# A change to a kernel

A Trainium2 kernel in Tile for eight cores. Each change is traced through the code before it is run; then its result is given, and at the end why.

## The inputs

From the reference program:

~~~python
D_MODEL = 1024
BATCH = 1
SEQ = 256
DEPTH = 2
D_MIX = D_MODEL
SB_WIDTH = D_MIX // 2
CONV_WIDTH = D_MIX - SB_WIDTH
SB_HEAD_DIM = 64
SB_HEADS = SB_WIDTH // SB_HEAD_DIM
CONV_K = 3
Q_BLOCK = 128
D_FF = 7 * D_MODEL // 2
N_EXPERTS = 8
TOP_K = 2
D_PLE = 256
N_DENSE = (DEPTH + 1) // 2
N_MOE = DEPTH // 2
D_IN_PROJ = 3 * SB_WIDTH + 3 * CONV_WIDTH
EPS = 1e-6
kernel_name = "hybrid_stickbreak_shortconv_moe_ple"
_drawn_inputs = setup_float32
def setup_float32(seed: int = 0) -> dict:
    key = jax.random.key(0)
    ks = jax.random.split(key, 24)
    def nrm(k, shape, scale):
        return jax.random.normal(k, shape, jnp.float32) * scale
    def gain(k, shape):
        return 1.0 + 0.02 * jax.random.normal(k, shape, jnp.float32)
    return {
        "x": nrm(ks[0], (BATCH, SEQ, D_MODEL), 1.0),
        "p": nrm(ks[1], (DEPTH, BATCH, SEQ, D_PLE), 1.0),
        "mix_norm_g": gain(ks[2], (DEPTH, D_MODEL)),
        "w_in": nrm(ks[3], (DEPTH, D_MODEL, D_IN_PROJ), D_MODEL ** -0.5),
        "q_norm_g": gain(ks[4], (DEPTH, SB_HEAD_DIM)),
        "k_norm_g": gain(ks[5], (DEPTH, SB_HEAD_DIM)),
        "conv_w": nrm(ks[6], (DEPTH, CONV_K, CONV_WIDTH), CONV_K ** -0.5),
        "conv_b": nrm(ks[7], (DEPTH, CONV_WIDTH), 0.02),
        "attn_out_g": gain(ks[8], (DEPTH, SB_WIDTH)),
        "conv_out_g": gain(ks[9], (DEPTH, CONV_WIDTH)),
        "w_o": nrm(ks[10], (DEPTH, D_MIX, D_MODEL), D_MIX ** -0.5),
        "ffn_norm_g": gain(ks[11], (DEPTH, D_MODEL)),
        "dense_w1": nrm(ks[12], (N_DENSE, D_MODEL, D_FF), D_MODEL ** -0.5),
        "dense_w3": nrm(ks[13], (N_DENSE, D_MODEL, D_FF), D_MODEL ** -0.5),
        "dense_w2": nrm(ks[14], (N_DENSE, D_FF, D_MODEL), D_FF ** -0.5),
        "router_w": nrm(ks[15], (N_MOE, D_MODEL, N_EXPERTS), D_MODEL ** -0.5),
        "moe_w1": nrm(ks[16], (N_MOE, N_EXPERTS, D_MODEL, D_FF), D_MODEL ** -0.5),
        "moe_w3": nrm(ks[17], (N_MOE, N_EXPERTS, D_MODEL, D_FF), D_MODEL ** -0.5),
        "moe_w2": nrm(ks[18], (N_MOE, N_EXPERTS, D_FF, D_MODEL), D_FF ** -0.5),
        "ple_norm_g": gain(ks[19], (DEPTH, D_MODEL)),
        "ple_gate_w": nrm(ks[20], (DEPTH, D_MODEL, D_MODEL), D_MODEL ** -0.5),
        "ple_proj_w": nrm(ks[21], (DEPTH, D_PLE, D_MODEL), D_PLE ** -0.5),
    }
def setup_float32(seed=0):
    import zlib
    import numpy as np
    out = dict(_drawn_inputs(seed))
    spreads = {}
    factors = {'q_norm_g': 3.925,
     'k_norm_g': 7.594,
     'attn_out_g': 2.98,
     'conv_out_g': 2.71,
     'ple_norm_g': 29.512,
     'ffn_norm_g': 3.111}
    for name, (base, spread) in spreads.items():
        noise = np.random.default_rng([zlib.crc32(name.encode()), seed]).standard_normal(out[name].shape)
        drawn = base * np.exp(spread * noise) if base else spread * noise
        out[name] = __import__('jax').numpy.asarray(drawn.astype(out[name].dtype))
    for name, factor in factors.items():
        out[name] = (out[name] * factor).astype(out[name].dtype)
    return out
def setup_inputs():
    return {k: jnp.asarray(v).astype(jnp.bfloat16) for k, v in setup_float32(0).items()}
~~~

## The kernel

This version passes the check below. Parts that the changes do not touch are left out, as marked.

~~~python
from concourse import mybir
import concourse.bass as bass
AX = ("core_a", "core_b", "hbm")
BF = mybir.dt.bfloat16
F16 = mybir.dt.float16
F32 = mybir.dt.float32
U32 = mybir.dt.uint32
AF = mybir.ActivationFunctionType
# ... lines 9 to 15 stand in the diff
        "conv_w": (None, None, AX),
        "conv_b": (None, AX),
        "dense_w1": (None, None, AX),
        "dense_w3": (None, None, AX),
        "dense_w2": (None, AX, None),
        "router_w": (None, AX, None),
        "moe_w1": (None, AX, None, None),
# ... lines 23 to 27 left out
def kernel(tc, ins, outs):
    nc = tc.nc
    V, S, T, P = nc.vector, nc.scalar, nc.tensor, nc.gpsimd
    from contextlib import ExitStack
    with ExitStack() as es:
        cst = es.enter_context(tc.sbuf_pool(name="cst", bufs=1))
        tmp = es.enter_context(tc.sbuf_pool(name="tmp", bufs=1))
        ring = es.enter_context(tc.sbuf_pool(name="ring", bufs=NR))
        early_es = ExitStack()
        early = early_es.enter_context(tc.sbuf_pool(name="early", bufs=1))
        psp = es.enter_context(tc.psum_pool(name="psp", bufs=2))
        def pA(shape=(128, 512), dt=F32):
            return psp.tile(list(shape), dt, name="pA")
        def pB(shape=(128, 512), dt=F32):
            return psp.tile(list(shape), dt, name="pB")
        def pS(shape=(128, 512), dt=F32):
            return psp.tile(list(shape), dt, name="pS")
        def pW(shape=(128, 512), dt=F32):
            return psp.tile(list(shape), dt, name="pW")
        SYNC = mybir.DependencyInfo(mybir.DependencyClass.Sync, mybir.DependencyReason.DATA)
        NOSYNC = mybir.DependencyInfo(mybir.DependencyClass.NoSync, mybir.DependencyReason.DATA)
        def table(name, after=()):
            t = S.preload_act_table_set(name)
            for a in after:
                tc.add_manual_dep(t.ins, a.ins.name, NOSYNC, reason="table")
            es.enter_context(tc.issue_after(t.ins))
        ET = mybir.EngineType
        es.enter_context(tc.manual_schedule(engines={ET.PE, ET.Activation, ET.DVE}))
        table("natural_log_exp_and_others")
        mxd = cst.tile([128, 2, 8, 128], F16, name="mxd")
        h1d = cst.tile([128, 2, 8, 128], F16, name="h1d")
        ffd = cst.tile([128, 2, 8, 128], F16, name="ffd")
# ... lines 60 to 71 stand in the diff
        semi = [0]
        def exchange(dst, src, **kw):
            s = cc.sems[semi[0]]
            semi[0] += 1
            inc = cc.remote_dma_broadcast_einops(dst, src, remote_sem=s, **kw)
            cc.wait_inc(s, inc, acquire=[dst])
        def allgather(dst, src):
            exchange(dst, src, repeat="R p f -> S p R f")
        def alltoall(dst, src):
            exchange(dst, src, rearrange="R p S f -> S p R f")
        pend = []
        mark_t = cst.tile([128, 1], F32, name="mark_t")
        def window(n):
            if not n:
                return
            trig = cc.last_trigger
            m = P.memset(mark_t[:], 0.0)
            tc.add_manual_dep(m.ins, trig.ins.name, NOSYNC, reason="window")
            for _ in range(n):
                if pend:
                    i = pend.pop(0)()
                    tc.add_manual_dep(i.ins, m.ins.name, SYNC, reason="window")
        pid_v = nc.vector.partition_id()
        G = cst.tile([72, 128], BF, name="G")
        V.memset(G[:], 0.0)
        xt = early.tile([128, 2, 1024], BF, name="xt")
        xr = ins["x"][0].rearrange("(b p) d -> p b d", p=128)
        L = nc.sync.dma_start
        D2 = P.dma_start
        L(out=xt[:, 0, :], in_=xr[:, 0, :])
# ... lines 102 to 108 stand in the diff
                (lambda slot=slot, seg=seg: L(out=win[l][:, :, slot, :], in_=v[:, :, seg, bass.ds(pid_sp * 64, 64)]))
                for slot, seg in ((0, 0), (1, 3), (2, 1), (3, 4), (4, 2), (5, 5))
            ]
        for f in win_loads(0):
            f()
        xo = early.tile([128, 2, 128], BF, name="xo")
        L(out=xo[:], in_=xr[:, :, bass.ds(pid_sp * 128, 128)])
        D2(out=G[64:66, 0:64], in_=ins["q_norm_g"][:, :])
        D2(out=G[66:68, 0:64], in_=ins["k_norm_g"][:, :])
        D2(out=G[64:70, 64:128], in_=ins["conv_w"].rearrange("l i c -> (l i) c"))
        D2(out=G[70:72, 64:128], in_=ins["conv_b"][:, :])
        D2(out=G[48:64, 0:64], in_=ins["attn_out_g"].rearrange("l (r p) -> (l r) p", p=64))
# ... lines 121 to 128 stand in the diff
                lambda: L(out=wo[l][64:128], in_=ins["w_o"][l, 512:1024].rearrange("(r p) n -> p r n", p=64)),
            ]
        def gw_loads(l):
            return [lambda: L(out=gw[l][:], in_=ins["ple_gate_w"][l].rearrange("(j p) n -> p j n", p=128))]
        for f in wo_loads(0):
            f()
        dw1 = ring.tile([128, 4096], BF, name="wk")
        dw3 = ring.tile([128, 4096], BF, name="wk")
        dw2 = ring.tile([128, 4096], BF, name="wk")
        w1v = dw1[:, 0:3584].rearrange("p (j f) -> p j f", j=8)
        w3v = dw3[:, 0:3584].rearrange("p (j f) -> p j f", j=8)
        w2v = dw2[0:112].rearrange("p (k n) -> p k n", k=4)
        for t, nm in ((w1v, "dense_w1"), (w3v, "dense_w3")):
            v = ins[nm][0].rearrange("(j p) f -> p j f", p=128)
            for hh in range(2):
                L(out=t[:, hh * 4 : hh * 4 + 4], in_=v[:, hh * 4 : hh * 4 + 4])
        v = ins["dense_w2"][0].rearrange("(k p) n -> p k n", p=112)
        L(out=w2v[:, 0:2], in_=v[:, 0:2])
# ... lines 147 to 154 stand in the diff
            return [
# ... lines 156 to 168 stand in the diff
                    i = ins[nm][0, 0, g * 512 : g * 512 + 512].rearrange("(k p) n -> p k n", p=128)[:, hh * 2 : hh * 2 + 2]
                else:
                    o = t[:].rearrange("p (j f) -> p j f", j=8)[:, hh * 4 : hh * 4 + 4]
                    i = ins[nm][0, 0].rearrange("(j p) f -> p j f", p=128)[:, hh * 4 : hh * 4 + 4, g * 512 : g * 512 + 512]
                return L(out=o, in_=i)
            return go
        pend += [moe_load(nm, g, hh) for g in range(7) for nm in ("moe_w1", "moe_w3", "moe_w2") for hh in range(2)]
        d = cst.tile([128, 128], F32, name="d")
        P.iota(d[:], [[1, 128]], base=0, channel_multiplier=-1, allow_small_or_imprecise_dtypes=True)
        idb = cst.tile([128, 128], BF, name="idb")
        V.tensor_scalar(out=idb[:], in0=d[:], scalar1=0.0, scalar2=None, op0=ALU.is_equal)
        onb = cst.tile([128, 128], BF, name="onb")
        V.memset(onb[:], 1.0)
        epsc = cst.tile([128, 1], F32, name="epsc")
        V.memset(epsc[:], EPS)
# ... lines 184 to 189 stand in the diff
        xT = early.tile([128, 2, 8, 128], F16, name="xT")
        sqx = tmp.tile([128, 2, 8, 128], BF, name="sq")
        for b in range(2):
            for h in range(2):
                hs = slice(h * 4, h * 4 + 4)
                ps = (pA if b == 0 else pB)((128, 4, 128), BF)
                for j in range(h * 4, h * 4 + 4):
# ... lines 197 to 202 stand in the diff
        P.tensor_scalar(out=idf[:], in0=d[:], scalar1=0.0, scalar2=None, op0=ALU.is_equal)
        trin = cst.tile([128, 128], F32, name="trin")
        P.tensor_scalar(out=trin[:], in0=d[:], scalar1=0.0, scalar2=-1.0, op0=ALU.is_le, op1=ALU.mult)
        ngm = cst.tile([128, 2, 128], BF, name="ngm")
        P.memset(ngm[:, 0], 0.0)
        P.tensor_scalar(out=ngm[:, 1], in0=d[:], scalar1=0.0, scalar2=-1e30, op0=ALU.is_le, op1=ALU.mult)
        tris = cst.tile([128, 128], BF, name="tris")
        P.tensor_scalar(out=tris[:], in0=d[:], scalar1=0.0, scalar2=None, op0=ALU.is_gt)
        ng32 = cst.tile([128, 128], F32, name="ng32")
        P.memset(ng32[:], -1.0)
        obd = cst.tile([128, 128], BF, name="obd")
# ... lines 214 to 219 stand in the diff
        P.iota(ioc[:], [[1, C]], base=0, channel_multiplier=0, allow_small_or_imprecise_dtypes=True)
        gown = cst.tile([128, 1], F32, name="gown")
        def gains():
            gps = pS((128, 72), BF)
            T.transpose(gps[:], G[:], idb[0:72, 0:72])
# ... lines 225 to 230 stand in the diff
        def scale_win(l, js):
            for j in js:
                w = win[l][:, j].rearrange("p s n -> p (s n)")
                V.tensor_scalar(out=w.bitcast(F16), in0=w, scalar1=GT[:, l * 8 + j : l * 8 + j + 1], scalar2=None, op0=ALU.mult)
        def squares(src, b):
            sq = sqt[0]
            V.tensor_tensor(out=sq[:, b, 0:3], in0=src[:, b, 0:3], in1=src[:, b, 0:3], op=ALU.mult)
            S.activation(sq[:, b, 5:8], src[:, b, 5:8], AF.Square)
            V.tensor_tensor(out=sq[:, b, 3:5], in0=src[:, b, 3:5], in1=src[:, b, 3:5], op=ALU.mult)
        sqt = [None]
        def new_sq():
            sqt[0] = tmp.tile([128, 2, 8, 128], BF, name="sq")
            return sqt[0]
        JS = (0, 1, 2, 5, 6, 7, 3, 4)
        def warm(n, ps=None):
            if ps is None:
                ps = pW((128, 128))
            for _ in range(n):
                T.matmul(ps[:, 0:128], onb[:], onb[:], start=True, stop=True)
        def colsum(ps, sq, b, ones):
            for i, j in enumerate(JS):
                T.matmul(ps, ones, sq[:, b, j], start=(i == 0), stop=(i == 7))
        def rsq(out, in_, scale, lnt=None):
            t = out if lnt is None else lnt
# ... lines 255 to 267 stand in the diff
        lo = slice(0, 64)
        def mix(l, hT, sq, hooks):
            w = win[l]
            for b in range(2):
                if sq is None:
                    sq = new_sq()
                if l:
                    squares(hT, b)
            def hook(name):
                for f in hooks.get(name, ()):
                    f()
# ... lines 279 to 281 left out
            pq = [pA((128, 2, 128)) for b in range(2)]
            ssq = [pS((128, 128)) for b in range(2)]
            scr = pW((128, 128))
            p3 = pW((128, 2, 128))
            sqk, v1, lnr, r, r2, pk, rq, qn, kn, z, aa, nn, ww = ([None, None] for _ in range(13))
            def proj(b, m):
# ... lines 288 to 331 stand in the diff
                    for m in range(2):
# ... lines 333 to 391 stand in the diff
            V.tensor_tensor(out=pay[hi], in0=t3, in1=p3[hi], op=ALU.mult)
            attend(0)
            allgather(mxd[:, 0], pay[:, 0])
            warm(6, scr)
            attend(1)
            allgather(mxd[:, 1], pay[:, 1])
            hook("end")
            warm(24, scr)
        def wo_stage(l, hooks):
            sq = new_sq()
# ... lines 402 to 410 stand in the diff
                f()
            for b in range(2):
                colsum(s[b][:], sq, b, obd[:])
                rsq(r[:, b], s[b][:], 1.0 / 512, lnt[:, b])
            warm(10, scr)
            for b in range(2):
                for h in range(2):
                    V.tensor_tensor(out=ms[:, b, h * 4 : h * 4 + 4], in0=mxd[:, b, h * 4 : h * 4 + 4], in1=r[:, b].unsqueeze(1).broadcast_to([128, 4, 128]), op=ALU.mult)
                for j in range(8):
                    T.matmul(o[b][:], wo[l][:, j, :].bitcast(F16), ms[:, b, j], start=(j == 0), stop=(j == 7))
            return o
        def ffn0(hooks):
            hT = h1d
            sq = new_sq()
            for b in range(2):
                squares(hT, b)
# ... lines 427 to 466 stand in the diff
                S.copy(pay[:, b, 4:8], o[b * 2 + 1][:])
                alltoall(ffd[:, b], pay[:, b])
        def ple_pT(l):
            ps = pS((128, 2, 2, 128), BF)
# ... lines 471 to 480 stand in the diff
            ps = pS((128, 2, 128))
# ... lines 482 to 487 stand in the diff
            sqx,
            {
                "gains": [gains],
                "dve_a": [lambda: scale_rows(wo[0], 48, range(4))],
                "pe_a": [],
# ... lines 493 to 499 stand in the diff
            V.tensor_tensor(out=pay[:, b], in0=o[b][:], in1=hres[0][:, b], op=ALU.add)
            allgather(h1d[:, b], pay[:, b])
        scale_rows(w3v, 16, range(5, 8))
        h1 = cst.tile([128, 2, 128], F32, name="h1r")
        hx = hres[0]
        oo = o
# ... lines 506 to 525 stand in the diff
                T.matmul(ps[b][:], idh[:], ffd[:, b, j], start=(j == 0), stop=(j == 7))
            V.tensor_tensor(out=pay[:, b], in0=ps[b][:], in1=h1[:, b], op=ALU.add)
# ... lines 528 to 534 stand in the diff
        ssq = pS((128, 2, 128))
        for b in range(2):
            squares(h2d, b)
        for b in range(2):
# ... lines 539 to 545 stand in the diff
        V.tensor_tensor(out=sg[:], in0=g[:], in1=r[:], op=ALU.mult)
# ... lines 547 to 563 stand in the diff
        hg = tmp.tile([128, 2, 128], F32, name="hg")
        hs = tmp.tile([128, 2, 128], F32, name="hs")
        pay = tmp.tile([128, 2, 80], F32, name="tpay")
        P.memset(pay[:, :, 73:80], 0.0)
        for b in range(2):
            V.tensor_scalar(out=hg[:, b], in0=h1[:, b], scalar1=gown[:], scalar2=None, op0=ALU.mult)
            S.activation(hs[:, b], h1[:, b], AF.Square)
            ps = pS((128, 137))
            T.transpose(ps[:, 0:128], hg[:, b], idf[:])
            T.matmul(ps[:, 128:136], hg[:, b], rw32[:], start=True, stop=True)
            T.matmul(ps[:, 136:137], hs[:, b], on32[:, 0:1], start=True, stop=True)
# ... lines 575 to 594 stand in the diff
        V.tensor_reduce(out=red[:], in_=tkd[:, :, :, 64:73].rearrange("p b r e -> p b e r"), axis=mybir.AxisListType.X, op=ALU.add)
        rt = small([128, 2], "rt")
        rsq(rt[:], red[:, :, 8], 1.0 / 1024)
        mxv = small([128, 2, 8], "mxv")
        mxi = small([128, 2, 8], "mxi", U32)
        for b in range(2):
# ... lines 601 to 607 left out
        V.tensor_tensor(out=o1[:], in0=io, in1=mif[:, :, 0:1].broadcast_to([128, 2, 8]), op=ALU.is_equal)
        o2 = small([128, 2, 8], "o2")
        V.tensor_tensor(out=o2[:], in0=io, in1=mif[:, :, 1:2].broadcast_to([128, 2, 8]), op=ALU.is_equal)
        mkb = small([128, 2, 8], "mkb", BF)
        V.tensor_tensor(out=mkb[:], in0=o1[:], in1=o2[:], op=ALU.add)
        sr = small([128, 2, 8], "sr")
        V.tensor_tensor(out=sr[:], in0=mkb[:], in1=rt[:].unsqueeze(2).broadcast_to([128, 2, 8]), op=ALU.mult)
        ps = pS((128, 2, 8))
        T.matmul(ps[:, 0], tris[:], mkb[:, 0], start=True, stop=True)
        T.matmul(ps[:, 1], tris[:], mkb[:, 1], start=True, stop=False)
        T.matmul(ps[:, 1], onb[:], mkb[:, 0], start=False, stop=True)
# ... lines 619 to 623 left out
        sel = late.tile([128, 2, C], F16, name="sel")
# ... lines 625 to 627 left out
        V.tensor_tensor(out=g2[:, :, 1], in0=mxv[:, :, 1], in1=mxv[:, :, 0], op=ALU.subtract)
        V.tensor_tensor(out=g2[:, :, 1], in0=g2[:, :, 1], in1=rt[:], op=ALU.mult)
        ex = S.activation(g2[:, :, 1], g2[:, :, 1], AF.Exp)
        table("silu_and_others", [ex])
        den = small([128, 2], "den")
        V.tensor_scalar(out=den[:], in0=g2[:, :, 1], scalar1=1.0, scalar2=None, op0=ALU.add)
        V.reciprocal(g2[:, :, 0], den[:])
        V.tensor_tensor(out=g2[:, :, 1], in0=g2[:, :, 1], in1=g2[:, :, 0], op=ALU.mult)
        V.tensor_tensor(out=o1[:], in0=o1[:], in1=g2[:, :, 0:1].broadcast_to([128, 2, 8]), op=ALU.mult)
        V.tensor_tensor(out=o2[:], in0=o2[:], in1=g2[:, :, 1:2].broadcast_to([128, 2, 8]), op=ALU.mult)
        cmb = small([128, 2, 8], "cmb")
        V.tensor_tensor(out=cmb[:], in0=o1[:], in1=o2[:], op=ALU.add)
# ... lines 640 to 649 left out
        A = late.tile([128, 28, C], F16, name="A")
        yo = [pW((128, 4, C)), pW((128, 4, C))]
        cm = late.tile([128, 8, 2, C], F16, name="cm")
        combT = late.tile([128, 8, 2, 128], F16, name="combT")
        def down(g):
            w2 = mw["moe_w2", g][:].rearrange("p (k n) -> p k n", k=4)
# ... lines 656 to 658 left out
        for g in range(7):
            y = [pA((128, 4, C)), pB((128, 4, C))]
            for yi, nm in ((0, "moe_w1"), (1, "moe_w3")):
                w = mw[nm, g][:].rearrange("p (j f) -> p j f", j=8)
                for f in range(4):
                    for j in range(8):
                        T.matmul(y[yi][:, f], w[:, j, f * 128 : f * 128 + 128], X[:, j], start=(j == 0), stop=(j == 7))
            sl = late.tile([128, 4, C], F16, name="sl", bufs=2)
            last = S.activation(sl[:], y[0][:], AF.Silu)
            V.tensor_tensor(out=A[:, g * 4 : g * 4 + 4], in0=y[1][:], in1=sl[:], op=ALU.mult)
            if g:
                down(g - 1)
            if g == 1:
                for e in range(8):
                    for b in range(2):
                        V.tensor_scalar(out=cm[:, e, b], in0=ioc[:], scalar1=pos[:, b, e : e + 1], scalar2=cmb[:, b, e : e + 1], op0=ALU.is_equal, op1=ALU.mult)
                scale_rows(gw[1], 40)
            if g in (3, 4):
                ps = pS((128, 4, 2, 128), F16)
                for e in range(4):
                    for b in range(2):
# ... lines 680 to 686 stand in the diff
        yp = late.tile([128, 8, 128], F16, name="yp")
        for hh in range(2):
            ps = pA((128, 4, 128), F16)
            for m in range(4):
                T.transpose(ps[0:C, m], yc[:, hh * 4 + m], idh[:])
            (V.tensor_copy if hh == 0 else S.copy)(yp[0:C, hh * 4 : hh * 4 + 4], ps[0:C])
        alltoall(yyd[0:C], yp[0:C])
        warm(16)
        ps = [pA((128, 128)) for b in range(2)]
        pay = tmp.tile([128, 2, 128], F16, name="hpay")
        for b in range(2):
            for e in range(8):
                T.matmul(ps[b][:], yyd[0:C, e], combT[0:C, e, b], start=(e == 0), stop=(e == 7))
            V.tensor_tensor(out=pay[:, b], in0=ps[b][:], in1=h1[:, b], op=ALU.add)
            allgather(h2d[:, b], pay[:, b])
        ps = pB((128, 2, 128))
        h2t = late.tile([128, 2, 128], F32, name="h2t")
        for b in range(2):
            for e in range(8):
                T.matmul(ps[:, b], combT[0:C, e, b], yyd[0:C, e], start=(e == 0), stop=(e == 7))
        V.tensor_tensor(out=h2t[:], in0=ps[:], in1=h1t[:], op=ALU.add)
        warm(6)
        sq = new_sq()
        g = pA((128, 2, 128))
        ssq = pS((128, 2))
        r = small([128, 2], "rt")
        sg = tmp.tile([128, 2, 128], F32, name="sgp")
        opay = tmp.tile([128, 2, 128], BF, name="opay")
        for b in range(2):
            squares(h2d, b)
        for b in range(2):
            for j in range(8):
# ... lines 719 to 728 stand in the diff
        for b in range(2):
            V.tensor_tensor(out=opay[:, b], in0=sg[:, b], in1=h2t[:, b], op=ALU.add)
            allgather(oud[:, b], opay[:, b])
            L(out=outs[0][0, b * 128 : b * 128 + 128, :], in_=oud[:, b].rearrange("p r n -> p (r n)"))
~~~

## The check

Each version is built for the chip and then run in the instruction-level simulator with its race detector on. The run must end, and the outputs must be finite and agree with the reference within bounds. A version can fail by a data race, a semaphore race, a deadlock, NaN or inf, wrong values, a read of memory that it has not written, or a refusal by the build. The simulator fills memory that was never written with NaN and refuses most reads of bytes that still belong to an earlier tile. Tile gives a tile its slot at its first write; tiles of one tag take their slots in the order in which the code first writes them, while other ready work may be reordered; a deadlock over slots is found when the kernel is built.

## Change 1, to the kernel above

~~~diff
--- before.py
+++ after.py
@@ -9,7 +9,8 @@
 ALU = mybir.AluOpType
 EPS = 1e-6
 C = 96
-NR = 11
+NR = 12
+NL = 5
 def input_shard_spec():
     return {
         "w_o": (None, None, AX),
@@ -60,12 +61,12 @@
         h2d = cst.tile([128, 2, 8, 128], F16, name="h2d")
         h3d = h1d
         tkd = cst.tile([128, 2, 8, 80], F32, name="tkd")
-        yyd = cst.tile([128, 8, 128], F16, name="yyd")
-        oud = cst.tile([128, 2, 8, 128], BF, name="oud")
+        yyd = ffd[:, 0]
+        oud = mxd[:].bitcast(BF)
         cc = es.enter_context(
             tc.collective(
                 replica_groups=[list(range(8))],
-                shared_outs=[t[:] for t in (mxd, h1d, ffd, h2d, tkd, yyd, oud)],
+                shared_outs=[t[:] for t in (mxd, h1d, ffd, h2d, tkd)],
                 sems=20,
             )
         )
@@ -102,7 +103,7 @@
         L(out=xt[:, 1, :], in_=xr[:, 1, :])
         pid_sp = nc.sync.partition_id()
         nc.scalar.dma_start(out=G[0:16, :], in_=ins["mix_norm_g"].rearrange("l (j p) -> (l j) p", p=128))
-        win = [cst.tile([128, 8, 6, 64], BF, name=f"win{l}") for l in range(2)]
+        win = [early.tile([128, 8, 6, 64], BF, name=f"win{l}") for l in range(2)]
         def win_loads(l):
             v = ins["w_in"][l].rearrange("(j p) (s n) -> p j s n", p=128, s=6)
             return [
@@ -121,8 +122,8 @@
         D2(out=G[48:64, 64:128], in_=ins["conv_out_g"].rearrange("l (r p) -> (l r) p", p=64))
         D2(out=G[16:32, :], in_=ins["ffn_norm_g"].rearrange("l (j p) -> (l j) p", p=128))
         D2(out=G[32:48, :], in_=ins["ple_norm_g"].rearrange("l (j p) -> (l j) p", p=128))
-        wo = [cst.tile([128, 8, 128], BF, name=f"wo{l}") for l in range(2)]
-        gw = [cst.tile([128, 8, 128], BF, name=f"gw{l}") for l in range(2)]
+        wo = [early.tile([128, 8, 128], BF, name=f"wo{l}") for l in range(2)]
+        gw = [(cst if l else early).tile([128, 8, 128], BF, name=f"gw{l}") for l in range(2)]
         def wo_loads(l):
             return [
                 lambda: L(out=wo[l][0:64], in_=ins["w_o"][l, 0:512].rearrange("(r p) n -> p r n", p=64)),
@@ -147,8 +148,8 @@
         for f in win_loads(1)[0:3]:
             f()
         pend.append(lambda: L(out=w2v[:, 2:4], in_=v[:, 2:4]))
-        pw = cst.tile([128, 2, 2, 128], BF, name="pw")
-        pt = cst.tile([128, 2, 2, 256], BF, name="pt")
+        pw = early.tile([128, 2, 2, 128], BF, name="pw")
+        pt = early.tile([128, 2, 2, 256], BF, name="pt")
         rw = cst.tile([128, 8], BF, name="rw")
         pend += gw_loads(0)
         def p_loads(l):
@@ -156,13 +157,15 @@
                 lambda: L(out=pw[:, l], in_=ins["ple_proj_w"][l].rearrange("(k p) n -> p k n", p=128)),
                 lambda: L(out=pt[:, l], in_=ins["p"][l, 0].rearrange("(b p) d -> p b d", p=128)),
             ]
-        pend += p_loads(0) + win_loads(1)[3:6]
-        pend += wo_loads(1) + [lambda: L(out=rw[:], in_=ins["router_w"][0])] + p_loads(1) + gw_loads(1)
+        pend += p_loads(0) + p_loads(1) + win_loads(1)[3:6]
+        pend += wo_loads(1) + [lambda: L(out=rw[:], in_=ins["router_w"][0])] + gw_loads(1)
         mw = {}
+        late2 = []
         def moe_load(nm, g, hh):
             def go():
                 if hh == 0:
-                    mw[nm, g] = ring.tile([128, 4096], BF, name="wk")
+                    k = len(mw)
+                    mw[nm, g] = (late2[0] if NR <= k < NR + NL else ring).tile([128, 4096], BF, name="wk")
                 t = mw[nm, g]
                 if nm == "moe_w2":
                     o = t[:].rearrange("p (k n) -> p k n", k=4)[:, hh * 2 : hh * 2 + 2]
@@ -184,6 +187,9 @@
         on32 = cst.tile([128, 64], F32, name="on32")
         V.memset(on32[:], 1.0)
         GT = cst.tile([128, 72], F32, name="GT")
+        warm0 = pW((128, 128))
+        for _ in range(14):
+            T.matmul(warm0[:], onb[:], onb[:], start=True, stop=True)
         gps0 = pS((128, 16), BF)
         T.transpose(gps0[:], G[0:16, :], idb[0:16, 0:16])
         V.tensor_copy(GT[:, 0:16], gps0[:])
@@ -197,6 +203,8 @@
                     T.transpose(ps[:, j % 4], xt[:, b, j * 128 : j * 128 + 128], idb[:])
                 V.tensor_tensor(out=xT[:, b, hs], in0=ps[:], in1=GT[:, h * 4 : h * 4 + 4].unsqueeze(2).broadcast_to([128, 4, 128]), op=ALU.mult)
                 S.activation(sqx[:, b, hs], ps[:], AF.Square)
+        for _ in range(8):
+            T.matmul(warm0[:], onb[:], onb[:], start=True, stop=True)
         idh = cst.tile([128, 128], F16, name="idh")
         P.tensor_scalar(out=idh[:], in0=d[:], scalar1=0.0, scalar2=None, op0=ALU.is_equal)
         idf = cst.tile([128, 128], F32, name="idf")
@@ -214,6 +222,8 @@
         P.memset(obd[:], 0.0)
         P.memset(obd[0:64, 0:64], 1.0)
         P.memset(obd[64:128, 64:128], 1.0)
+        mhalf = cst.tile([128, 2], F32, name="mhalf")
+        P.memset(mhalf[:], -0.5)
         io8 = cst.tile([128, 8], F32, name="io8")
         P.iota(io8[:], [[1, 8]], base=0, channel_multiplier=0, allow_small_or_imprecise_dtypes=True)
         ioc = cst.tile([128, C], F16, name="ioc")
@@ -225,6 +235,7 @@
             V.tensor_copy(GT[:, 16:72], gps[:, 16:72])
             V.tensor_scalar(out=GT[0:64, 64:66], in0=GT[0:64, 64:66], scalar1=0.125, scalar2=None, op0=ALU.mult)
             V.tensor_copy(gown[:], GT[:, bass.ds(pid_v + 24, 1)])
+            V.tensor_scalar(out=GT[:, 40:48], in0=GT[:, 40:48], scalar1=16.0, scalar2=None, op0=ALU.mult)
         def scale_rows(t3, col, js=range(8)):
             for j in js:
                 V.tensor_scalar(out=t3[:, j].bitcast(F16), in0=t3[:, j], scalar1=GT[:, col + j : col + j + 1], scalar2=None, op0=ALU.mult)
@@ -255,13 +266,13 @@
             S.activation(t, in_, AF.Ln, bias=epsc[0 : out.shape[0]], scale=scale)
             return S.activation(out, t, AF.Exp, scale=-0.5)
         hres = [None]
-        hres[0] = cst.tile([128, 2, 128], F32, name="hresx")
+        hres[0] = early.tile([128, 2, 128], F32, name="hresx")
         def own_x():
             ps = pS((128, 2, 128), BF)
             for b in range(2):
                 T.transpose(ps[:, b], xo[:, b], idb[:])
             S.copy(hres[0][:], ps[:])
-        cu = [cst.tile([128, 2 + 256], F32, name=f"cu{l}") for l in range(2)]
+        cu = [early.tile([128, 2 + 256], F32, name=f"cu{l}") for l in range(2)]
         for l in range(2):
             P.memset(cu[l][:, 0:2], 0.0)
         hi = slice(64, 128)
@@ -288,44 +299,46 @@
                 for j in range(8):
                     T.matmul(pq[b][:, m], W(m, j), hT[:, b, j], start=(j == 0), stop=(j == 7))
                 if m:
-                    sqk[b] = tmp.tile([64, 2, 128], F32, name=f"sqk{b}")
+                    sqk[b] = early.tile([64, 2, 128], F32, name=f"sqk{b}")
                     S.activation(sqk[b][:], pq[b][lo], AF.Square)
             def sums(b):
                 colsum(ssq[b][:], sq, b, onb[:])
-                v1[b] = tmp.tile([64, 128], F32, name=f"v1{b}")
+                v1[b] = early.tile([64, 128], F32, name=f"v1{b}")
                 V.tensor_scalar(out=v1[b][:], in0=ssq[b][lo], scalar1=EPS / 1024, scalar2=EPS * EPS, op0=ALU.mult, op1=ALU.add)
             def qk_sums(b):
                 pk[b] = pB((64, 2, 128))
                 T.matmul(pk[b][:], on32[lo, :], sqk[b][:], start=True, stop=True)
-                rq[b] = tmp.tile([64, 2, 128], F32, name=f"rq{b}")
+                rq[b] = early.tile([64, 2, 128], F32, name=f"rq{b}")
                 V.scalar_tensor_tensor(out=rq[b][:], in0=pk[b][:], scalar=1.0 / 64, in1=v1[b][:].unsqueeze(1).broadcast_to([64, 2, 128]), op0=ALU.mult, op1=ALU.add)
                 rsq(rq[b][:], rq[b][:], 1.0)
             def proj3(b):
                 for j in range(8):
                     T.matmul(p3[:, b], W(2, j), hT[:, b, j], start=(j == 0), stop=(j == 7))
             def token_r(b):
-                lnr[b] = tmp.tile([128, 128], F32, name=f"lnr{b}")
+                lnr[b] = early.tile([128, 128], F32, name=f"lnr{b}")
                 S.activation(lnr[b][:], ssq[b][:], AF.Ln, bias=epsc[:], scale=1.0 / 1024)
                 S.activation(r[:, b], lnr[b][:], AF.Exp, scale=-0.5)
                 S.activation(r2[hi, b], lnr[b][hi], AF.Exp, scale=-1.0)
             def qk(b):
-                kn[b] = tmp.tile([64, 128], F32, name=f"kn{b}")
+                kn[b] = early.tile([64, 128], F32, name=f"kn{b}")
                 V.scalar_tensor_tensor(out=kn[b][:], in0=pq[b][lo, 1], scalar=GT[lo, 66 + l : 67 + l], in1=rq[b][:, 1], op0=ALU.mult, op1=ALU.mult)
-                qn[b] = tmp.tile([64, 128], F32, name=f"qn{b}")
+                qn[b] = early.tile([64, 128], F32, name=f"qn{b}")
                 V.scalar_tensor_tensor(out=qn[b][:], in0=pq[b][lo, 0], scalar=GT[lo, 64 + l : 65 + l], in1=rq[b][:, 0], op0=ALU.mult, op1=ALU.mult)
                 z[b] = pB((128, 2, 128))
                 T.matmul(z[b][:, 0 : b + 1], idb[:], ngm[:, 1 - b : 2], start=True, stop=False)
                 for kb in range(b + 1):
                     T.matmul(z[b][:, kb], kn[kb][:], qn[b][:], start=False, stop=(kb == b))
-            r = tmp.tile([128, 2, 128], F32, name="r")
-            r2 = tmp.tile([128, 2, 128], F32, name="r2")
+            r = early.tile([128, 2, 128], F32, name="r")
+            r2 = early.tile([128, 2, 128], F32, name="r2")
             if l == 0:
-                for m in range(2):
-                    for b in range(2):
-                        proj(b, m)
+                for b in range(2):
+                    proj(b, 0)
+                sums(0)
+                for b in range(2):
+                    proj(b, 1)
+                sums(1)
                 hook("gains")
                 for b in range(2):
-                    sums(b)
                     qk_sums(b)
             else:
                 for b in range(2):
@@ -333,59 +346,63 @@
                         proj(b, m)
                     sums(b)
                     qk_sums(b)
-            token_r(0)
+            for b in range(2):
+                lnr[b] = early.tile([128, 128], F32, name=f"lnr{b}")
+                aa[b] = early.tile([128, 2, 128], F32, name=f"aa{b}")
+            S.activation(lnr[0][:], ssq[0][:], AF.Ln, bias=epsc[:], scale=1.0 / 1024)
             proj3(0)
             qk(0)
             hook("dve_a")
-            token_r(1)
             proj3(1)
             qk(1)
-            hook("pe_a")
-            for b in range(2):
-                aa[b] = tmp.tile([128, 2, 128], F32, name=f"aa{b}")
+            S.activation(r[:, 0], lnr[0][:], AF.Exp, scale=-0.5)
             S.activation(aa[0][:, 0], z[0][:, 0], AF.Abs)
+            S.activation(r2[hi, 0], lnr[0][hi], AF.Exp, scale=-1.0)
             S.activation(aa[0][:, 0], aa[0][:, 0], AF.Exp, scale=-1.0)
+            S.activation(lnr[1][:], ssq[1][:], AF.Ln, bias=epsc[:], scale=1.0 / 1024)
             S.activation(aa[0][:, 0], aa[0][:, 0], AF.Ln, bias=1.0)
             S.activation(aa[1][:], z[1][:], AF.Abs)
+            S.activation(r[:, 1], lnr[1][:], AF.Exp, scale=-0.5)
             S.activation(aa[1][:], aa[1][:], AF.Exp, scale=-1.0)
+            S.activation(r2[hi, 1], lnr[1][hi], AF.Exp, scale=-1.0)
             S.activation(aa[1][:], aa[1][:], AF.Ln, bias=1.0)
-            vT = tmp.tile([64, 2, 128], F16, name="vT")
-            V.tensor_tensor(out=vT[:], in0=p3[lo], in1=r[lo], op=ALU.mult)
-            pv = pS((128, 2, 64), F16)
-            for b in range(2):
-                T.transpose(pv[:, b], vT[:, b], idh[lo, lo])
-            warm(10, scr)
-            ur = tmp.tile([128, 2, 128], F32, name="ur")
-            for b in range(2):
-                V.tensor_tensor(out=ur[hi, b], in0=pq[b][hi, 0], in1=r2[hi, b], op=ALU.mult)
-            for b in range(2):
-                V.tensor_tensor(out=cu[l][hi, 2 + b * 128 : 130 + b * 128], in0=pq[b][hi, 1], in1=ur[hi, b], op=ALU.mult)
-            vt = tmp.tile([128, 2, 64], F16, name="vt")
-            V.tensor_copy(vt[:], pv[:])
-            tt = tmp.tile([128, 256], F32, name="tt")
-            cw = 64 + 3 * l
             def soft(b):
                 nk = b + 1
-                nn[b] = tmp.tile([128, 2, 128], F32, name=f"nn{b}")
+                nn[b] = early.tile([128, 2, 128], F32, name=f"nn{b}")
                 V.scalar_tensor_tensor(out=nn[b][:, 0:nk], in0=z[b][:, 0:nk], scalar=0.0, in1=aa[b][:, 0:nk], op0=ALU.max, op1=ALU.add)
                 if b:
                     T.matmul(z[b][:, 0:2], trin[:], nn[b][:], start=False, stop=False, skip_group_check=True)
                     T.matmul(z[b][:, 0], ng32[:], nn[b][:, 1], start=False, stop=True, skip_group_check=True)
                 else:
                     T.matmul(z[b][:, 0], trin[:], nn[b][:, 0], start=False, stop=True, skip_group_check=True)
-                ww[b] = tmp.tile([128, 2, 128], F16, name=f"ww{b}")
+                ww[b] = early.tile([128, 2, 128], F16, name=f"ww{b}")
                 S.activation(ww[b][:, 0:nk], z[b][:, 0:nk], AF.Exp)
-            pay = tmp.tile([128, 2, 128], F16, name="mpay")
+            warm(6, scr)
+            soft(0)
+            vT = early.tile([64, 2, 128], F16, name="vT")
+            V.tensor_tensor(out=vT[:], in0=p3[lo], in1=r[lo], op=ALU.mult)
+            pv = pS((128, 2, 64), F16)
+            for b in range(2):
+                T.transpose(pv[:, b], vT[:, b], idh[lo, lo])
+            warm(5, scr)
+            ur = early.tile([128, 2, 128], F32, name="ur")
+            for b in range(2):
+                V.tensor_tensor(out=ur[hi, b], in0=pq[b][hi, 0], in1=r2[hi, b], op=ALU.mult)
+            for b in range(2):
+                V.tensor_tensor(out=cu[l][hi, 2 + b * 128 : 130 + b * 128], in0=pq[b][hi, 1], in1=ur[hi, b], op=ALU.mult)
+            vt = early.tile([128, 2, 64], F16, name="vt")
+            V.tensor_copy(vt[:], pv[:])
+            tt = early.tile([128, 256], F32, name="tt")
+            cw = 64 + 3 * l
+            pay = early.tile([128, 2, 128], F16, name="mpay")
             av = pS((128, 2, 128))
             def attend(b):
                 for kb in range(b + 1):
                     T.matmul(av[0:64, b], vt[:, kb], ww[b][:, kb], start=(kb == 0), stop=(kb == b))
                 S.copy(pay[lo, b], av[0:64, b])
-            soft(0)
             V.tensor_scalar(out=tt[hi], in0=cu[l][hi, 2:258], scalar1=GT[hi, cw + 2 : cw + 3], scalar2=GT[hi, 70 + l : 71 + l], op0=ALU.mult, op1=ALU.add)
+            soft(1)
             V.scalar_tensor_tensor(out=tt[hi], in0=cu[l][hi, 1:257], scalar=GT[hi, cw + 1 : cw + 2], in1=tt[hi], op0=ALU.mult, op1=ALU.add)
-            warm(8, scr)
-            soft(1)
             V.scalar_tensor_tensor(out=tt[hi], in0=cu[l][hi, 0:256], scalar=GT[hi, cw : cw + 1], in1=tt[hi], op0=ALU.mult, op1=ALU.add)
             t3 = tt[hi].rearrange("p (b n) -> p b n", b=2)
             V.tensor_tensor(out=t3, in0=t3, in1=r[hi], op=ALU.mult)
@@ -402,9 +419,9 @@
             s = [pS((128, 128)) for b in range(2)]
             o = [pA((128, 128)) for b in range(2)]
             scr = pW((128, 128))
-            r = tmp.tile([128, 2, 128], F16, name="rm")
-            lnt = tmp.tile([128, 2, 128], F32, name="lnm")
-            ms = tmp.tile([128, 2, 8, 128], F16, name="big")
+            r = early.tile([128, 2, 128], F16, name="rm")
+            lnt = early.tile([128, 2, 128], F32, name="lnm")
+            ms = early.tile([128, 2, 8, 128], F16, name="big")
             for b in range(2):
                 squares(mxd, b)
             for f in hooks:
@@ -427,40 +444,55 @@
             for f in hooks.get("start", ()):
                 f()
             ssq = pS((128, 2, 128))
-            r = tmp.tile([128, 2, 128], F32, name="rf")
+            r = early.tile([128, 2, 128], F32, name="rf")
             a = early.tile([128, 4, 2, 128], F16, name="a0")
             o = [pW((128, 4, 128)), pW((128, 4, 128)), pB((128, 4, 128)), pB((128, 4, 128))]
-            pay = tmp.tile([128, 2, 8, 128], F16, name="big")
+            pay = early.tile([128, 2, 8, 128], F16, name="big")
             def second(k, b):
                 for m in range(8):
                     T.matmul(o[b * 2 + m // 4][:, m % 4], w2v[:, k, m * 128 : m * 128 + 128], a[0:112, k, b], start=(k == 0 and m % 4 == 0), stop=(k == 3), skip_group_check=True)
-            def first(f):
-                y = pA((128, 2, 2, 128))
-                for b in range(2):
-                    for yi, w in ((0, w1v), (1, w3v)):
-                        for j in range(8):
-                            T.matmul(y[0:112, yi, b], w[:, j, f * 112 : f * 112 + 112].bitcast(F16), hT[:, b, j], start=(j == 0), stop=(j == 7))
-                return y
-            for f in range(4):
-                y = first(f)
-                if f == 0:
-                    for b in range(2):
-                        colsum(ssq[:, b], sq, b, onb[:])
-                    ex = rsq(r[:], ssq[:], 1.0 / 1024)
-                    table("silu_and_others", [ex])
+            def first(f, y, b):
+                for yi, w in ((0, w1v), (1, w3v)):
+                    for j in range(8):
+                        T.matmul(y[0:112, yi, b], w[:, j, f * 112 : f * 112 + 112].bitcast(F16), hT[:, b, j], start=(j == 0), stop=(j == 7))
+            last = []
+            def act(f, y):
                 u1 = early.tile([128, 2, 128], F32, name="u1", bufs=2)
                 V.tensor_tensor(out=u1[0:112], in0=y[0:112, 0], in1=r[0:112], op=ALU.mult)
                 sg = early.tile([128, 2, 128], F32, name="sg", bufs=2)
-                last = S.activation(sg[0:112], u1[0:112], AF.Silu)
+                last[:] = [S.activation(sg[0:112], u1[0:112], AF.Silu)]
                 u3 = early.tile([128, 2, 128], F32, name="u3", bufs=2)
                 V.tensor_tensor(out=u3[0:112], in0=y[0:112, 1], in1=r[0:112], op=ALU.mult)
                 V.tensor_tensor(out=a[0:112, f], in0=u3[0:112], in1=sg[0:112], op=ALU.mult)
-                if f:
-                    for b in range(2):
-                        second(f - 1, b)
                 for g in hooks.get(f, ()):
                     g()
-            table("natural_log_exp_and_others", [last])
+            y0 = pA((128, 2, 2, 128))
+            first(0, y0, 0)
+            colsum(ssq[:, 0], sq, 0, onb[:])
+            first(0, y0, 1)
+            colsum(ssq[:, 1], sq, 1, onb[:])
+            ex = rsq(r[:], ssq[:], 1.0 / 1024)
+            table("silu_and_others", [ex])
+            y1 = pA((128, 2, 2, 128))
+            for b in range(2):
+                first(1, y1, b)
+            act(0, y0)
+            y2 = pA((128, 2, 2, 128))
+            for b in range(2):
+                first(2, y2, b)
+            act(1, y1)
+            for b in range(2):
+                second(0, b)
+            y3 = pA((128, 2, 2, 128))
+            for b in range(2):
+                first(3, y3, b)
+            act(2, y2)
+            for b in range(2):
+                second(1, b)
+            act(3, y3)
+            for b in range(2):
+                second(2, b)
+            table("natural_log_exp_and_others", last)
             for b in range(2):
                 second(3, b)
                 V.tensor_copy(pay[:, b, 0:4], o[b * 2][:])
@@ -471,10 +503,10 @@
             for b in range(2):
                 for k in range(2):
                     T.transpose(ps[:, k, b], pt[:, l, b, k * 128 : k * 128 + 128], idb[:])
-            pT = tmp.tile([128, 2, 2, 128], BF, name="pT")
+            pT = early.tile([128, 2, 2, 128], BF, name="pT")
             V.tensor_copy(pT[:], ps[:])
             return pT
-        pp0 = cst.tile([128, 2, 128], F32, name="pp0")
+        pp0 = early.tile([128, 2, 128], F32, name="pp0")
         pp1 = cst.tile([128, 2, 128], F32, name="pp1")
         def ple_proj0():
             pT = ple_pT(0)
@@ -482,6 +514,13 @@
             for k in range(2):
                 T.matmul(ps[:], pw[:, 0, k], pT[:, k], start=(k == 0), stop=(k == 1))
             V.tensor_scalar(out=pp0[:], in0=ps[:], scalar1=0.5, scalar2=None, op0=ALU.mult)
+        def ple_proj1():
+            pT = ple_pT(1)
+            ps = pS((128, 2, 128))
+            for b in range(2):
+                for k in range(2):
+                    T.matmul(ps[:, b], pT[:, k, b], pw[:, 1, k], start=(k == 0), stop=(k == 1))
+            V.tensor_scalar(out=pp1[:], in0=ps[:], scalar1=0.5, scalar2=None, op0=ALU.mult)
         mix(
             0,
             xT,
@@ -493,7 +532,7 @@
                 "end": [own_x, lambda: scale_rows(wo[0], 48, range(4, 8)), lambda: scale_rows(w1v, 16)],
             },
         )
-        window(8)
+        window(6)
         o = wo_stage(0, [lambda: scale_rows(w3v, 16, range(5))])
         pay = tmp.tile([128, 2, 128], F16, name="hpay")
         for b in range(2):
@@ -506,20 +545,19 @@
         def h1_add():
             for b in range(2):
                 V.tensor_tensor(out=h1[:, b], in0=oo[b][:], in1=hx[:, b], op=ALU.add)
-        window(11)
+        window(15)
         warm(24)
         ffn0(
             {
                 "start": [h1_add],
                 0: [lambda: scale_rows(gw[0], 32)],
-                1: [ple_proj0, lambda: scale_win(1, range(2))],
-                2: [lambda: scale_win(1, range(2, 8))],
+                1: [ple_proj0, ple_proj1],
+                2: [lambda: scale_win(1, range(8))],
             }
         )
-        window(1)
         warm(20)
         ps = [pS((128, 128)) for b in range(2)]
-        h2 = cst.tile([128, 2, 128], F32, name="h2r")
+        h2 = early.tile([128, 2, 128], F32, name="h2r")
         pay = tmp.tile([128, 2, 128], F16, name="hpay")
         for b in range(2):
             for j in range(8):
@@ -528,7 +566,7 @@
             allgather(h2d[:, b], pay[:, b])
         for b in range(2):
             V.tensor_tensor(out=h2[:, b], in0=ps[b][:], in1=h1[:, b], op=ALU.add)
-        window(4)
+        window(3)
         warm(16)
         sq = new_sq()
         g = pA((128, 2, 128))
@@ -539,7 +577,7 @@
             for j in range(8):
                 T.matmul(g[:, b], gw[0][:, j].bitcast(F16), h2d[:, b, j], start=(j == 0), stop=(j == 7))
             colsum(ssq[:, b], sq, b, onb[:])
-        r = tmp.tile([128, 2, 128], F32, name="rf")
+        r = early.tile([128, 2, 128], F32, name="rf")
         ex = rsq(r[:], ssq[:], 1.0 / 1024)
         table("silu_and_others", [ex])
         sg = tmp.tile([128, 2, 128], F32, name="sgp")
@@ -547,17 +585,17 @@
         th = S.activation(sg[:], sg[:], AF.Tanh, scale=0.5)
         table("natural_log_exp_and_others", [th])
         V.scalar_tensor_tensor(out=sg[:], in0=sg[:], scalar=1.0, in1=pp0[:], op0=ALU.add, op1=ALU.mult)
-        h3 = cst.tile([128, 2, 128], F32, name="h3r")
+        h3 = early.tile([128, 2, 128], F32, name="h3r")
         pay = tmp.tile([128, 2, 128], F16, name="hpay")
         for b in range(2):
             V.tensor_tensor(out=pay[:, b], in0=sg[:, b], in1=h2[:, b], op=ALU.add)
             allgather(h3d[:, b], pay[:, b])
         V.tensor_tensor(out=h3[:], in0=sg[:], in1=h2[:], op=ALU.add)
-        window(8)
-        warm(50)
+        window(7)
+        warm(76)
         rw32 = cst.tile([128, 8], F32, name="rw32")
         mix(1, h3d, None, {"end": [lambda: scale_rows(wo[1], 56), lambda: V.tensor_copy(rw32[:], rw[:])]})
-        window(4)
+        window(3)
         o = wo_stage(1, [])
         for b in range(2):
             V.tensor_tensor(out=h1[:, b], in0=o[b][:], in1=h3[:, b], op=ALU.add)
@@ -575,20 +613,15 @@
             S.copy(pay[:, b, 0:64].bitcast(F16), ps[:, 0:128])
             S.copy(pay[:, b, 64:73], ps[:, 128:137])
             allgather(tkd[:, b], pay[:, b])
+        early_es.close()
+        late = es.enter_context(tc.sbuf_pool(name="late", bufs=1, reuse_waits="tile"))
+        late2.append(es.enter_context(tc.sbuf_pool(name="late2", bufs=NL, reuse_waits="tile")))
         window(60)
         ps = pA((128, 2, 128))
         for b in range(2):
             T.transpose(ps[:, b], h1[:, b], idf[:])
         h1t = cst.tile([128, 2, 128], F32, name="h1t")
         V.tensor_copy(h1t[:], ps[:])
-        pT = ple_pT(1)
-        ps = pS((128, 2, 128))
-        for b in range(2):
-            for k in range(2):
-                T.matmul(ps[:, b], pT[:, k, b], pw[:, 1, k], start=(k == 0), stop=(k == 1))
-        V.tensor_scalar(out=pp1[:], in0=ps[:], scalar1=0.5, scalar2=None, op0=ALU.mult)
-        early_es.close()
-        late = es.enter_context(tc.sbuf_pool(name="late", bufs=1, reuse_waits="tile"))
         def small(shape, name, dt=F32):
             return tmp.tile(list(shape), dt, name=name)
         red = small([128, 2, 9], "red")
@@ -680,7 +713,6 @@
                         T.transpose(ps[0:C, e, b], cm[:, g * 4 - 12 + e, b], idh[:])
                 V.tensor_copy(combT[0:C, g * 4 - 12 : g * 4 - 8], ps[0:C])
         down(6)
-        table("natural_log_exp_and_others", [last])
         yc = late.tile([128, 8, C], F16, name="yc")
         V.tensor_copy(yc[:, 0:4], yo[0][:])
         S.copy(yc[:, 4:8], yo[1][:])
@@ -719,10 +751,9 @@
                 T.matmul(g[:, b], h2d[:, b, j], gw[1][:, j].bitcast(F16), start=(j == 0), stop=(j == 7))
             for i, j in enumerate(JS):
                 T.matmul(ssq[:, b : b + 1], sq[:, b, j], onb[:, 0:1], start=(i == 0), stop=(i == 7))
-        ex = rsq(r[:], ssq[:], 1.0 / 1024)
-        table("silu_and_others", [ex])
+        V.tensor_scalar(out=r[:], in0=ssq[:], scalar1=1024 * EPS, scalar2=None, op0=ALU.add)
         rh = small([128, 2], "rh")
-        V.tensor_scalar(out=rh[:], in0=r[:], scalar1=0.5, scalar2=None, op0=ALU.mult)
+        P.tensor_tensor(out=rh[:], in0=r[:], in1=mhalf[:], op=ALU.pow)
         for b in range(2):
             S.activation(sg[:, b], g[:, b], AF.Tanh, scale=rh[:, b : b + 1])
             V.scalar_tensor_tensor(out=sg[:, b], in0=sg[:, b], scalar=1.0, in1=pp1[:, b], op0=ALU.add, op1=ALU.mult)
~~~

### Trace

1. Hunks in order.
   - Header: `NR` 11→12, `NL = 5`. `yyd` becomes `ffd[:, 0]`, `oud` becomes `mxd` bitcast to BF.
   - `win`, `wo`, `gw[0]`, `pw`, `pt`, `hresx`, `cu`, `pp0`, `h2r`, `h3r` and the mix, wo and ffn scratch move to pool `early`.
   - `pend` order: `p_loads(1)` comes forward; ring tiles 12..16 go to pool `late2`.
   - `warm0` is a new pW tile with 14+8 matmuls.
   - `mhalf` is new; `GT[:, 40:48]` is multiplied by 16.
   - `mix`: `sums(0)`, `sums(1)` now precede `hook("gains")`; `token_r` is unrolled; `soft` moves up.
   - `ffn0` is unrolled; `ple_proj1` is called there; window counts change.
   - `early_es.close()` precedes `window(60)`. The final rsq becomes add plus GpSimd pow, and two table loads go.

2. Aliases. Could a peer's `alltoall(yyd...)` land in `ffd[:, 0]` before this core has read it? A peer's `yp` needs every core's `tkd` payload, which follows from h1, h3 and the h2 payload, itself computed from `T.matmul(ps[b][:], idh[:], ffd[:, b, j]...)`. The read is upstream of the write. For `oud`, the last `mxd` reads are in `wo_stage(1)`, upstream of `tkd` too. Shapes hold: `ffd[:, 0]` is [128,8,128] F16. Exchanges: mix 4, h1d 2, ffd 2, h2d 2, h3d 2, tkd 2, yyd 1, h2d 2, oud 2 = 19, under 20 semaphores.

3. `pend`. Entries before the MoE loads: w2v 1, gw0 1, p 2+2, win 3, wo 2, rw 1, gw1 1 = 13; then 42, total 55.
   - `window(6)` issues w2v, gw0 and all four p loads, so `pt[:, 1]` and `pw[:, 1]` are written ahead of `ple_proj1`.
   - `window(15)` issues the other 7 and 8 MoE loads, so `win[1]` is loaded in full.
   - Windows 3, 7, 3 bring the MoE loads to 11, 18, 21; the 21st is tile k=10. Is `late2[0]` indexed while the list is empty? Tile k=12 is the 25th load, in `window(60)`, after `late2.append`.
   - Ring: dw1, dw3, dw2 plus k=0..8 fill 12 slots; k=9..11 reuse the three dense slots; k=17..20 reuse those of k=0, 1, 3 and 4. The waits of k=9..11 point backwards; those of k=17..20 are on matmuls written later, which need none of the waiting loads, and SP is not in `manual_schedule`.

4. Space in bytes per partition, 32-byte padding.
   - cst: exchanges 16384, tkd 5120, mark 32, G 256, gw1 2048, rw 32, d 512, idb+onb 512, epsc 32, on32 256, GT 288, idh 256, idf 512, trin 512, ngm 512, tris 256, ng32 512, obd 256, mhalf 32, io8 32, ioc 192, gown 32, pp1 1024, h1r 1024, rw32 32, h1t 1024 = 31680.
   - tmp: sq 4096, hpay 512, sgp 1024, hg and hs 2048, tpay 640, opay 512, small tiles about 770 = about 9600.
   - ring: 12×8192 = 98304.
   - early: inputs xt, xo, xT 8704; win 12288; wo 4096; gw0 2048; pw and pt 3072; hresx 1024; cu 2112; mix scratch 20224 in all (sqk 2048, v1 1024, rq 2048, lnr 1024, kn and qn 2048, r and r2 2048, aa 2048, vT 512, ur 1024, vt 256, tt 1024, nn 2048, ww 1024, mpay 512 = 18688, so the 20224 corrects to 18688); rm and lnm 1536; big 4096; rf 1024; a0 2048; u1, sg, u3 6144; pT, pp0, h2r, h3r 4096 = 70976.
   - Sum about 210560, against 208 KiB = 212992, the size the Trainium skill's SBUF page gives as roughly usable. `late` (about 20.6 KB printed) and `late2` (40960) fit inside the early region. Some late lines are left out, but about 9 KB remains there.

5. `mix(0)`, pS slots. `psum_pool(name="psp", bufs=2)` gives two slots per tag, and four tags of two one-bank tiles take all 8 banks, as many as the skill's PSUM page counts.
   - `gps0` is released after `V.tensor_copy(GT[:, 0:16], gps0[:])`.
   - `ssq = [pS((128, 128)) for b in range(2)]` is two separate tiles. `sums(0)` first writes `ssq[0]`, `sums(1)` first writes `ssq[1]`: both pS slots are taken.
   - Next comes `hook("gains")`, holding `gains`: `gps = pS((128, 72), BF)` and `T.transpose(gps[:], G[:], idb[0:72, 0:72])`. This is a third pS tile. Which one can be released for it?

6. Readers of `ssq[0]`: the DVE `tensor_scalar` into `v1[0]`, then `S.activation(lnr[0][:], ssq[0][:], AF.Ln, ...)`. The second stands after the loop that calls `qk_sums`. `ssq[1]` has an even later reader, the Ln into `lnr[1]`. So the gps transpose needs the Ln into `lnr[0]` to have finished.

7. Can that Ln run before the transpose? `manual_schedule(engines={ET.PE, ET.Activation, ET.DVE})` fixes the written order on those three engines.
   - ACT before that Ln: `rsq(rq[0]...)` and `rsq(rq[1]...)`, from `qk_sums`.
   - `rsq(rq[0])` reads what the DVE `scalar_tensor_tensor` wrote from `pk[0]`.
   - `pk[0]` is written by `T.matmul(pk[b][:], on32[lo, :], sqk[b][:]...)`, after the gps transpose on PE.
   - DVE too has gains' `V.tensor_copy(GT[:, 16:72], gps[:, 16:72])` ahead of the `rq` op.
   
   The cycle: gps transpose → slot of `ssq[0]` → Ln(lnr[0]) → rsq(rq[0]) on ACT → rq on DVE → pk matmul on PE → gps transpose. It holds at the first call of `mix`.

8. Does the old order have it? There `hook("gains")` ran before `sums(b)`: gps took a slot first, its DVE copy freed it, and `ssq[1]` could take it. Moving both `sums` ahead removed that free slot. In `mix(1)` no "gains" hook exists, and `pv` comes after both Ln reads.

9. Other PSUM tags. pW: warm0 finishes before `p3` and `scr` both need slots. `ffn0`: y0, y1 fill pA; y2's first write waits for `act(0, y0)`, whose DVE reads need `ssq` and `rsq`, both already issued. This closes.

10. Tail arithmetic. `rh = (ssq + 1024·EPS)^-0.5` with gw[1] scaled by 16 equals the old 0.5·(ssq/1024+EPS)^-0.5. `pow` on GpSimd takes SBUF operands only (`r`, `mhalf`), so no PSUM rule is broken; whether that op is supported there the Trainium skill does not say. Tanh runs under `silu_and_others`, as in layer 0, and no Exp or Ln follows.

11. Weighing: aliases, loads, space and tail close on printed lines. The pS cycle lies in fixed engine orders and does not depend on timing; it would be met while the schedule is built. The forecast is a deadlock over PSUM slots at `gains` in `mix(0)`.

Verdict before the run: it deadlocks (chance of passing: 8 in 100).

### Result

The version deadlocked.

~~~text
concourse.bass_interp.DeadlockException: Deadlock detected!
Tile pS_331 (needed by I-332, InstMatmult from kernel.py::234) is waiting for a slot of tag 'pS' (without tag= or offset=, a tile's tag is its name) of pool 'psp' (bufs=2); all of that tag's slots are held by pS_269, pS_270.
If the tiles on a line above must be live at the same time, raise bufs= for their tag or give some of them another tag.
Core 0, ins I-333, InstTensorCopy from kernel.py::235 deadlocked waiting for instruction I-332, InstMatmult from kernel.py::234 to complete in instruction I-333
Core 0, ins I-334, InstTensorScalarPtr from kernel.py::236 deadlocked waiting for instruction I-333, InstTensorCopy from kernel.py::235 to complete in instruction I-334
Core 0, ins I-335, InstTensorCopy from kernel.py::237 deadlocked waiting for instruction I-333, InstTensorCopy from kernel.py::235 to complete in instruction I-335
Core 0, ins I-335, InstTensorCopy from kernel.py::237 deadlocked waiting for instruction I-334, InstTensorScalarPtr from kernel.py::236 to start in instruction I-335
Core 0, ins I-336, InstTensorScalarPtr from kernel.py::238 deadlocked waiting for instruction I-333, InstTensorCopy from kernel.py::235 to complete in instruction I-336
Core 0, ins I-336, InstTensorScalarPtr from kernel.py::238 deadlocked waiting for instruction I-335, InstTensorCopy from kernel.py::237 to start in instruction I-336
Core 0, ins I-338, InstMatmult from kernel.py::310 deadlocked waiting for instruction I-332, InstMatmult from kernel.py::234 to start in instruction I-338
Core 0, ins I-340, InstTensorScalarPtr from kernel.py::312 deadlocked waiting for instruction I-338, InstMatmult from kernel.py::310 to complete in instruction I-340
Core 0, ins I-340, InstTensorScalarPtr from kernel.py::312 deadlocked waiting for instruction I-336, InstTensorScalarPtr from kernel.py::238 to start in instruction I-340
Core 0, ins I-341, InstActivation from kernel.py::266 deadlocke
~~~

## Trying a fix

Steps 5 to 7 found it: `pS_331`, needed by I-332, is `gps`; `pS_269` and `pS_270` are `ssq`. I-338 is the `pk` matmul, I-340 the `rq` operation. The repair must release `gps` before `ssq[1]` is written, so `hook("gains")` goes just before `sums(1)`.

~~~diff
--- before.py
+++ after.py
@@ -337,6 +337,6 @@
                 for b in range(2):
                     proj(b, 1)
+                hook("gains")
                 sums(1)
-                hook("gains")
                 for b in range(2):
                     qk_sums(b)
~~~

With `ssq[0]` in one slot, `gps` takes the other, its VectorE copy frees it, and `sums(1)` follows. VectorE has only `v1[0]` to finish first, so no wait points forward. `pv` and `av` come after both Ln reads of `ssq`. No tile or count is added. The risks left are faults the deadlock hid: the aliased exchange buffers and `pow` on GpSimd. The printed lines support the first. Chance of passing: 77 in 100.

The patched version passed the check.

The run confirms that the swap ends the deadlock and that nothing behind it fails the check; the patched version was not run on a chip. The patch cures the fault for the check. It gives up `sums(1)` ahead of `gains`. In "The repair must release `gps` before `ssq[1]` is written", "must" is too strong: the Ln into `lnr[0]` placed before `hook("gains")` would free the slot of `ssq[0]`.

## Why change 1 failed

The rule that decides is that a tag has two slots, from `psum_pool(name="psp", bufs=2)`, and that each is held until its tile's last access, for `ssq` and `gps` a reader. `manual_schedule` fixes the order in which those readers come. Before the change `gains` ran ahead of either `sums`, so its tile was read and released before a second `ssq` tile needed a slot.

On a chip. The build stops while the instructions are being ordered, so no program exists and nothing reaches a chip.

The trace in hindsight. The forecast was right, and for the right cause; steps 5 to 7 decided it. The counts of steps 2 to 4 hold where printed lines give them: 19 exchanges, 13 plus 42 loads and about 210560 bytes, with the mix scratch at 18688, the figure to which step 4 itself corrects its 20224.

Step 4 is wrong in calling its late total of about 20.6 KB printed: the printed late tiles alone give 19072 bytes, and the rest likely is `X`, whose declaration is left out. That the tiles fit is not affected. Step 10 left GpSimd `pow` open; the patched version keeps that line, so the check accepts it. That pass likewise settles the aliases and the space for the check.

To carry over. When first writes are moved ahead of a hook or helper under a fixed engine order, count the live tiles of each tag that the helper uses, in PSUM or SBUF, at its first write, and check whether the reader that would free a slot waits for the helper, directly or through the order of other engines.
